# A change to a kernel

A Trainium2 kernel in raw Bass. Each change is traced through the code before it is run; then its result is given, and at the end why.

## The inputs

From the reference program:

~~~python
D_MODEL = 1024
BATCH = 1
SEQ = 1024
DEPTH = 2
DEC_BATCH = 8
DEC_SEQ = 1
PAST_LEN = 2048
PAGE_SIZE = 128
A_HEADS = 4
A_DK = 128
A_DV = 128
HGRN_CHUNK = 64
B_HEADS = 8
B_KV_HEADS = 2
B_GROUP = B_HEADS // B_KV_HEADS
B_HD = 64
L_CMP = 32
D_CMP = 16
CMP_HID = 64
L_SLC = 64
N_SEL = 16
WINDOW = 512
Q_BLOCK = 128
SEL_FORCE = 1e9
CONV_DIM = D_MODEL
CONV_W = 3
D_FF = 2816
EPS = 1e-6
N_A = (DEPTH + 1) // 2
N_C = DEPTH // 2
AB_MIX = A_HEADS * A_DV + B_HEADS * B_HD
KV_W = 2 * B_KV_HEADS * B_HD
AB_SPLIT = (A_HEADS * A_DK, A_HEADS * A_DK, A_HEADS * A_DV, A_HEADS * A_DV,
            B_HEADS * B_HD, KV_W, KV_W, KV_W, 3 * B_HEADS)
AB_IN = sum(AB_SPLIT)
kernel_name = 'hgrn2_nsa_shortconv_convffn_step'
_drawn_inputs = setup_inputs
def setup_inputs(seed: int = 0) -> dict:
    key = jax.random.key(seed)
    ks = iter(jax.random.split(key, 32))
    def nrm(shape, scale):
        return jax.random.normal(next(ks), shape, jnp.float32) * scale
    def gain(shape):
        return 1.0 + nrm(shape, 0.05)
    n_pages = PAST_LEN // PAGE_SIZE
    n_used = DEC_BATCH * n_pages
    n_pool = (5 * n_used + 3) // 4
    wb = min(WINDOW, PAST_LEN)
    page_table = jax.random.permutation(next(ks), n_pool)[:n_used].reshape(DEC_BATCH, n_pages).astype(jnp.int32)
    return {
        'x_prompt': nrm((BATCH, SEQ, D_MODEL), 1.0),
        'x_sample': nrm((DEC_BATCH, DEC_SEQ, D_MODEL), 1.0),
        'cache_cmp_kv': nrm((n_pool, PAGE_SIZE, N_A, 2, B_KV_HEADS, B_HD), 1.0),
        'cache_slc_kv': nrm((n_pool, PAGE_SIZE, N_A, 2, B_KV_HEADS, B_HD), 1.0),
        'state_win_kv': nrm((N_A, DEC_BATCH, wb, 2, B_KV_HEADS, B_HD), 1.0),
        'state_hgrn': nrm((N_A, DEC_BATCH, A_HEADS, A_DK, A_DV), 0.5),
        'state_sconv': nrm((N_C, DEC_BATCH, CONV_W - 1, CONV_DIM), 1.0),
        'state_ffn': nrm((DEPTH, DEC_BATCH, CONV_W - 1, 2 * D_FF), 1.0),
        'page_table': page_table,
        'norm_mix': gain((DEPTH, D_MODEL)),
        'norm_ffn': gain((DEPTH, D_MODEL)),
        'norm_final': gain((D_MODEL,)),
        'ab_w_in': nrm((N_A, D_MODEL, AB_IN), D_MODEL ** -0.5),
        'ab_w_out': nrm((N_A, AB_MIX, D_MODEL), AB_MIX ** -0.5),
        'hgrn_lb_logits': nrm((N_A + 1, A_HEADS * A_DK), 0.5),
        'hgrn_norm': gain((N_A, A_HEADS * A_DV)),
        'cmp_pe': nrm((N_A, 2, L_CMP, B_HD), 0.5),
        'cmp_w1': nrm((N_A, 2, L_CMP * B_HD, CMP_HID), (L_CMP * B_HD) ** -0.5),
        'cmp_w2': nrm((N_A, 2, CMP_HID, B_HD), CMP_HID ** -0.5),
        'c_w_in': nrm((N_C, D_MODEL, 3 * CONV_DIM), D_MODEL ** -0.5),
        'c_conv': nrm((N_C, CONV_W, CONV_DIM), CONV_W ** -0.5),
        'c_w_out': nrm((N_C, CONV_DIM, D_MODEL), CONV_DIM ** -0.5),
        'ffn_up': nrm((DEPTH, D_MODEL, 2 * D_FF), D_MODEL ** -0.5),
        'ffn_conv': nrm((DEPTH, CONV_W, 2 * D_FF), CONV_W ** -0.5),
        'ffn_down': nrm((DEPTH, D_FF, D_MODEL), D_FF ** -0.5),
    }
def setup_inputs(seed=0):
    import zlib
    import numpy as np
    out = dict(_drawn_inputs(seed))
    spreads = {}
    factors = {}
    for name, (base, spread) in spreads.items():
        noise = np.random.default_rng([zlib.crc32(name.encode()), seed]).standard_normal(out[name].shape)
        drawn = base * np.exp(spread * noise) if base else spread * noise
        out[name] = __import__('jax').numpy.asarray(drawn.astype(out[name].dtype))
    for name, factor in factors.items():
        out[name] = (out[name] * factor).astype(out[name].dtype)
    return out
~~~

## The kernel

This version passes the check below. Parts that the changes do not touch are left out, as marked.

~~~python
from contextlib import ExitStack, contextmanager
import numpy as np
import concourse.bass as bass
from concourse import mybir
F32 = mybir.dt.float32
F16 = mybir.dt.float16
I32 = mybir.dt.int32
ALU = mybir.AluOpType
ACT = mybir.ActivationFunctionType
AX_X = mybir.AxisListType.X
ds = bass.ds
P = 128
# ... lines 13 to 17 left out
NC = T // P
# ... lines 19 to 25 left out
HB, HD = 8, 64
PAST, PAGE = 2048, 128
NPG = PAST // PAGE
NPOOL = 160
WIN = 512
CMP, STRIDE = 32, 16
NCP = T // STRIDE - 1
NCS = PAST // STRIDE - 1
NBLK = PAST // 64 + 1
STEPS = STRIDE // 2
# ... lines 36 to 42 left out
class Chain:
    def __init__(self, engine, sem):
        self.engine, self.sem, self.base, self.k = engine, sem, 0, 0
    def up(self, instruction):
        instruction.then_inc(self.sem, 1)
        self.k += 1
    def settle(self):
        self.engine.wait_ge(self.sem, self.base + self.k)
    def link(self, instruction):
        self.up(instruction)
        self.settle()
    @contextmanager
    def turns(self, count, per):
        start = self.base + self.k
        with self.engine.Fori(0, count) as i:
            self.base, self.k = i * per + start, 0
            yield i
            assert self.k == per, f"the body raises {self.k} times, not {per}"
        self.base, self.k = start + count * per, 0
# ... lines 62 to 83 left out
def program(nc, x, wk8, wdn, small, cst, hmask, s_hgrn, wgate, pages, cmp_t, slc_kt, slc_v, win_kt, win_v, state_win,
            w1, w2, pe_t, csn, bias_w, bias_s, tri, table, table_c, s_ff, w_ff, s_sc, w_sc,
            o_y, o_hgrn_p, o_hgrn_s, o_cmp_p, o_slc_p, o_win_p, o_cmp_s, o_slc_s, o_win_s, o_sc, o_ff):
    with ExitStack() as ctx:
        def sb(name, shape, dt=F32):
            return ctx.enter_context(nc.sbuf_tensor(name, shape, dt))
        def sem(name):
            return ctx.enter_context(nc.semaphore(name))
# ... lines 92 to 94 left out
        R = sb("R", [P, 31900])
# ... lines 96 to 99 left out
        pg = sb("pg", [1, NB * NPG], I32)
# ... lines 101 to 120 left out
        VH = reg(o + 10248, NC + 2, P)
        AM = reg(o + 11528, 2, (LEV + 1) * P)
        AT = reg(o + 13576, 2, P)
        KN = reg(o + 13832, 2, P)
        OT = reg(o + 14088, TT)
        S = reg(o + 15120, P)
        EE = reg(o + 15248, NC)
        VMs = reg(o + 11528, NB, P)[0:NB]
        WG = sb("WG", [P, KD, 3 * HB])
        HM = sb("HM", [P, LEV + 1, P])
        KVT = reg(8256, 4, TT)
        VSL, VWN = reg(12384, NC, P), reg(13408, NC, P)
        SNT = reg(14432, 6, P)
        GT = reg(15200, NC + 1, 3 * HB)
# ... lines 135 to 141 stand in the diff
        KCP, VCP = reg(28736, P), reg(29888, P)
        TMP = reg(30672, 512)[0:64]
        HID = [reg(n, 512)[0:64] for n in (31184, 14432)]
        W2 = reg(31696, 2, HD)[0:64]
        PB = reg(31824, 2)[0:64]
        PEX = reg(31828, 2, CMP)
        PBT = reg(31892, 2, 2)[0:64]
        QB = reg(30016, NB, NB * HB)
        KW = hT[:, :, :].rearrange("p a b -> p (a b)")[:, 0:NB * WIN].rearrange("p (b n) -> p b n", b=NB)
        VW = hT[:, :, :].rearrange("p a b -> p (a b)")[:, NB * WIN:2 * NB * WIN].rearrange(
            "p (b t n) -> p b t n", b=NB, t=WIN // P)
        KB = [reg(19520 + n * PAST, PAST) for n in range(2)]
        VB = [reg(23616 + n * PAST, NPG, P) for n in range(2)]
        TRI, TA, TB = (reg(23616 + n * 1089, NBLK, NBLK)[0:64] for n in range(3))
        SX, SB = reg(15416, PAST + 1)[0:64], reg(17465, PAST + 1)[0:64]
        PTS, PTW = reg(17465, NPG, 64), reg(27712, WIN // P, 64)
# ... lines 158 to 191 left out
        HN = reg(0, KD, TT)
# ... lines 193 to 213 left out
        vm_here = sem("vm_here")
        sn_here = sem("sn_here")
        so_here = sem("so_here")
        at_here = sem("at_here")
        oc_here = sem("oc_here")
        s_here = sem("s_here")
        ot_here = sem("ot_here")
        ot_sq = sem("ot_sq")
        mix_here = sem("mix_here")
        sn_out = sem("sn_out")
        s_out = sem("s_out")
        half_used = sem("half_used")
        nat_out = sem("nat_out")
# ... lines 227 to 232 stand in the diff
        bias_in = sem("bias_in")
        tri_in = sem("tri_in")
        qb_zero = sem("qb_zero")
        qb_here = sem("qb_here")
        sx_max = sem("sx_max")
        sx_exp = sem("sx_exp")
        pc_here = sem("pc_here")
        kb_in = [sem(f"kb_in{n}") for n in range(2)]
        kb_sw = [sem(f"kb_sw{n}") for n in range(2)]
        kb_used = sem("kb_used")
        vb_in = [sem(f"vb_in{n}") for n in range(2)]
        vb_sw = [sem(f"vb_sw{n}") for n in range(2)]
        vb_used = sem("vb_used")
# ... lines 246 to 297 left out
        def wait_full(e, u, i=None, per=0):
            e.wait_ge(ps_full, at(i, per, u - 1))
        def wait_free(e, u, i=None, per=0):
            e.wait_ge(ps_free[u % 2], at(i, per // 2, u // 2))
        def wait_emptied(e, u, i=None, per=0):
            wait_free(e, u + 2, i, per)
# ... lines 304 to 316 left out
        def parts_unit(q):
            u = U_H + (q // 2) * HEAD_PS
            return U_C if q == NB else u + (17 if q % 2 else 6)
        def kv_unit(q):
            u = U_H + (q // 2) * HEAD_PS
            return U_C + 1 if q == NB else u + (19 if q % 2 else 9)
# ... lines 323 to 338 left out
        def spans(i):
            return ((1, slice((NC - 1 - i) * P, T)), (2, slice(T + (4 - min(i, 4)) * P, T + 640)),
                    (0, slice(T + 640, T + 640 + NCP)))
        def pages_of(engine, part, first, what, dst, signal, free):
            pages = [engine.value_load(pg[0:1, ds(first + n, 1)], min_val=0, max_val=NPOOL - 1) for n in part]
            free()
            for n, page in zip(part, pages):
                src = what[ds(page, 1)]
                src = src.rearrange("a p b -> p a b" if len(what.shape) == 3 else "a p k b -> p (a k) b")
                engine.dma_start(dst(n), src).then_inc(signal, 16)
        def key_page(engine, part, signals, i, b):
            pages_of(engine, part, i * (2 * NPG) + b * NPG, slc_kt,
                     lambda j: KB[b].unsqueeze(1)[:, :, j * P:(j + 1) * P], signals[b],
                     lambda: engine.wait_ge(kb_used, at(i, 2, b + 1)))
        def value_page(engine, part, signals, i, b):
            pages_of(engine, part, i * (2 * NPG) + b * NPG, slc_v, lambda j: VB[b][:, j:j + 1, :], signals[b],
                     lambda: engine.wait_ge(vb_used, at(i, 2, b + 1)))
        SP_PART, ACT_PART, POOL_PART = range(0, 5), range(5, 10), range(10, NPG)
# ... lines 357 to 367 left out
        def split_high(act, c, i=None, per=0, width=D):
            n = c % 2
            act.wait_ge(w_in[n], at(i, 8 * per, 16 * ((W_M + c) // 2 + 1)))
            act.activation(W2H[:, n, 0, 0:width], W[:, n, 0:width], ACT.Copy, scale=UNIT).then_inc(wh_here, 1)
        def split_low(dve, c, i=None, per=0, width=D):
            n = c % 2
            dve.wait_ge(wh_here, at(i, per, c + 1))
            dve.scalar_tensor_tensor(W2H[:, n, 1, 0:width], W[:, n, 0:width], UNIT, W2H[:, n, 0, 0:width],
                                     ALU.mult, ALU.subtract).then_inc(w_split, 1)
        @block.sync
        def _(sp):
            for k in range(KD):
                sp.dma_start(xT[:, k, :], x[:, k, :]).then_inc(x_in[k], 16)
            sp.dma_start(cs[:, :, :], cst).then_inc(c_in, 16)
            sp.dma_start(sm[:, :], small).then_inc(c_in, 16)
            sp.dma_start(HM[:, :, :], hmask).then_inc(c_in, 16)
            sp.dma_start(WG[:, :, :], wgate).then_inc(c_in, 16)
            sp.dma_start(pg[:, :], pages).then_inc(c_in, 16)
# ... lines 386 to 402 stand in the diff
                    wait_full(sp, U_H + h * HEAD_PS + k)
                    sp.dma_start(W[:, w % 2, 0:D], wk8[w + 2]).then_inc(w_in[w % 2], 16)
                wait_full(sp, parts_unit(2 * h))
                pages_in(2 * h + 1)
                if h + 1 < HA:
                    wait_full(sp, parts_unit(2 * h + 1))
                    pages_in(2 * h + 2)
            for n in range(6):
                wait_full(sp, kv_tile[n])
                sp.dma_start(W[:, n % 2, 0:D], wk8[W_KV + n + 2]).then_inc(w_in[n % 2], 16)
            wait_full(sp, U_G)
            sp.wait_ge(mix_here, HA)
            sp.dma_start(CSN, csn).then_inc(vec_in, 16)
            sp.dma_start(BW, bias_w).then_inc(vec_in, 16)
# ... lines 417 to 431 left out
            def after_tiles(name, index, following):
                c, n = STEP[name], PLAN_N[name]
                with sp.Fori(0, n // 2 - 1) as i:
                    for k in range(2):
                        sp.wait_ge(w_split, at(i, 2, c + k + 1))
                        sp.dma_start(W[:, k, 0:D].unsqueeze(1),
                                     wk8[ds(i * 2 + (index + 2 + k), 1)].rearrange("a p n -> p a n")
# ... lines 439 to 442 left out
            def after_down(name, chunks, following):
                c = STEP[name]
                with sp.Fori(0, KD - 1) as i:
                    for k in range(2):
                        sp.wait_ge(w_split, at(i, 2, c + k + 1))
                        sp.dma_start(W[:, k, :].unsqueeze(1), chunks[ds(i * 2 + 2 + k, 1)].rearrange("a p n -> p a n")
# ... lines 449 to 485 left out
            sp.wait_ge(snat_out, 16 * 6)
            sp.wait_ge(win_copied, 16)
            sp.wait_ge(sn_out, 16 * 5)
            sp.wait_ge(s_out, 16 * 5)
        @block.gpsimd
        def _(pool):
            pool.memset(eps[:, 0:1], EPS).then_inc(ps_free[0], 1)
            pool.memset(eps[:, 1:2], 0.0).then_inc(ps_free[1], 1)
            pool.memset(eps[:, 2:3], 0.0).then_inc(acc_here, 2)
            pool.memset(eps[:, 3:4], 0.0).then_inc(sn_out, 16)
            pool.memset(eps[:, 4:5], 0.0).then_inc(s_out, 16)
            pool.memset(eps[:, 5:6], 0.0).then_inc(st_here, 2)
            pool.memset(eps[:, 6:7], 0.0).then_inc(z_here, 1)
# ... lines 499 to 509 stand in the diff
                    g = G[:, lev, :].rearrange("p (n t m) -> p n t m", t=2, m=1 << lev)
                    q = QT[:, 0:T].rearrange("p (n t m) -> p n t m", t=2, m=1 << lev)
                    k = KT[:, 0:T].rearrange("p (n t m) -> p n t m", t=2, m=1 << lev)
                    pool.wait_ge(exp_here, h * (LEV + 2) + lev + 2)
                    pool.tensor_tensor(g[:, :, 0, :], g[:, :, 0, :], k[:, :, 0, :], ALU.mult)
                    pool.tensor_tensor(g[:, :, 1, :], g[:, :, 1, :], q[:, :, 1, :], ALU.mult).then_inc(g_here, 1)
                pool.wait_ge(s_here, h * (NC + 1) + 1)
# ... lines 517 to 522 stand in the diff
            wait_full(pool, U_S - 1)
            pool.memset(QB, 0.0).then_inc(qb_zero, 1)
            samples(pool, key_page, POOL_PART, kb_sw)
            pool.wait_ge(rank_done, 1)
            samples(pool, value_page, POOL_PART, vb_sw)
            wait_full(pool, U_S + 7)
            for k in range(HA):
                pool.tensor_copy(H2[:, k, 0, :], mix[:, k, :]).then_inc(mix_hi, 1)
                pool.wait_ge(mix_hi, k + 1)
                pool.tensor_tensor(H2[:, k, 1, :], mix[:, k, :], H2[:, k, 0, :], ALU.subtract).then_inc(mix_a, 1)
            def ffn_rows(tiles, pairs):
                with pool.Fori(0, KF // 2) as i:
                    for p in range(2):
                        for n in range(2):
# ... lines 537 to 539 left out
                            o18 = FO[:, ds(t, 1), :]
# ... lines 541 to 543 left out
                            pool.tensor_copy(smp[:, :, :, 0], FS[:, ds(t, 1), 1, :]).then_inc(st_here, 1)
                        row = Z2[:, ds(i * 2 + p, 1), :, :]
# ... lines 546 to 556 left out
            with pool.Fori(0, KD // 2) as i:
                for n in range(2):
                    t = i * 2 + n
                    pool.wait_ge(u_here, at(i, 2, 2 * KF + n + 1))
                    o18 = CO[:, ds(t, 1), :]
# ... lines 562 to 564 left out
                    pool.tensor_copy(smp[:, :, :, 0], CSS[:, ds(t, 1), 1, :]).then_inc(st_here, 1)
                    row = Z2[:, ds(t, 1), :, :]
# ... lines 567 to 573 left out
        def _(act):
# ... lines 575 to 590 left out
            def parts_out(q):
                u = parts_unit(q)
                wait_full(act, u)
                if q:
                    wait_emptied(act, parts_unit(q - 1))
                hid = bank(u)[64:128]
                if q == 0:
                    act.activation(PBT.rearrange("p k r -> p (k r)"), hid[:, 1, 0:4], ACT.Copy)
                m = 512 if q < NB else 256
                act.activation(TMP[:, 0:m], hid[:, 0, 0:m], ACT.Copy).then_inc(tmp_here, 1)
            def hidden(q):
                cols = NCS if q < NB else NCP
                wait_emptied(act, parts_unit(q))
                h = HID[q % 2][:, 0:4 * cols].rearrange("p (k c) -> p k c", k=2)
                act.activation(h[:, 0, :], h[:, 0, :], ACT.Silu, bias=PB[:, 0:1])
                act.activation(h[:, 1, :], h[:, 1, :], ACT.Silu, bias=PB[:, 1:2]).then_inc(hid_here, 1)
            def compressed(q):
                cols = NCS if q < NB else NCP
                u = kv_unit(q)
                wait_full(act, u)
                kv = bank(u)
                act.activation(KC[:, q, 0:cols] if q < NB else KCP[:, 0:cols], kv[:, 0, 0:cols], ACT.Copy)
                act.activation(VC[0:cols, q, :] if q < NB else VCP[0:cols], kv[0:cols, 1, 0:P], ACT.Copy
                               ).then_inc(ps_free[u % 2], 1)
            for h in range(HA):
                u = U_H + h * HEAD_PS
                wait_full(act, u)
                act.activation(three(FT), wide(u), ACT.Sigmoid).then_inc(ps_free[u % 2], 1)
                act.wait_ge(f_here, h + 1)
                act.activation(AL, FT, ACT.Ln).then_inc(la_here, 1)
                wait_full(act, u + 1)
                act.activation(three(QT), wide(u + 1), ACT.Copy).then_inc(ps_free[(u + 1) % 2], 1)
                act.wait_ge(a_here, (h + 1) * NC)
                act.activation(QE, AL[:, 0:T], ACT.Exp).then_inc(exp_here, 1)
                for lev in range(LEV):
                    act.wait_ge(diff_here, h * (LEV + 1) + lev + 1)
                    act.activation(G[:, lev, :], G[:, lev, :], ACT.Exp).then_inc(exp_here, 1)
                act.wait_ge(diff_here, (h + 1) * (LEV + 1))
                act.activation(KE, KE, ACT.Exp).then_inc(exp_here, 1)
                wait_full(act, u + 2)
                act.activation(three(VT), wide(u + 2), ACT.Copy).then_inc(ps_free[u % 2], 1)
                wait_full(act, u + 3)
                act.activation(three(mix[:, ds(h, 1), :].rearrange("p a n -> p (a n)")), wide(u + 3), ACT.Sigmoid
                               ).then_inc(ps_free[(u + 1) % 2], 1)
                wait_full(act, u + 4)
                act.activation(three(mix[:, ds(h + HA, 1), :].rearrange("p a n -> p (a n)")), wide(u + 4), ACT.Copy,
                               scale=HD ** -0.5).then_inc(ps_free[u % 2], 1)
                wait_full(act, u + 5)
                v = bank(u + 5)
                for n in range(2):
                    act.activation(VH[:, 4 * n:4 * n + 4, :], v[:, n, :].rearrange("p (a b) -> p a b", b=P), ACT.Copy)
                act.activation(VH[0:NB, NC:NC + 2, :], v[0:NB, 2, 0:2 * P].rearrange("p (a b) -> p a b", b=P),
                               ACT.Copy).then_inc(ps_free[(u + 1) % 2], 1)
                parts_out(2 * h)
                hidden(2 * h)
                act.wait_ge(sn_here, h + 1)
                act.dma_start(o_hgrn_s[:, ds(h, 1)].rearrange("b a k v -> k (b a) v"), SN).then_inc(sn_out, 16)
                compressed(2 * h)
                for c in range(NC):
                    act.wait_ge(oc_here, h * NC + c + 1)
                    act.activation(OT[:, c * P:(c + 1) * P], PS[:, 6, 0:P], ACT.Copy).then_inc(ot_here, 1)
                act.wait_ge(s_here, (h + 1) * (NC + 1))
                act.dma_start(o_hgrn_p[ds(h, 1)].rearrange("a k v -> k a v"), S.unsqueeze(1)).then_inc(s_out, 16)
                wait_emptied(act, att_unit(u, NC - 1))
                act.wait_ge(ot_here, (h + 1) * NC)
                act.activation(G[:, 0, 0:T], OT[:, 0:T], ACT.Square)
                act.activation(G[:, 1, 0:NB], OT[:, T:TT], ACT.Square).then_inc(ot_sq, 1)
                parts_out(2 * h + 1)
                wait_full(act, u + 18)
                act.activation(G[:, 2, :], bank(u + 18)[:, 0:2, :].rearrange("p a b -> p (a b)"), ACT.Sqrt,
                               bias=eps[:, 0:1])
                act.activation(G[:, 3, 0:NB], bank(u + 18)[:, 2, 0:NB], ACT.Sqrt,
                               bias=eps[:, 0:1]).then_inc(ps_free[(u + 18) % 2], 1)
                hidden(2 * h + 1)
                compressed(2 * h + 1)
            act.wait_ge(sn_out, 16 * (HA + 1))
            kv_out = (o_cmp_p[:, 0], o_cmp_p[:, 1], o_slc_p[:, 0], o_slc_p[:, 1], o_win_p[:, 0], o_win_p[:, 1])
            kv_out_s = (o_cmp_s[:, 0], o_cmp_s[:, 1], o_slc_s[:, 0], o_slc_s[:, 1], o_win_s[:, WIN - 1, 0],
# ... lines 669 to 672 left out
            def hold(n):
                wait_full(act, kv_tile[n])
                act.activation(three(held[n]), wide(kv_tile[n]), ACT.Copy).then_inc(ps_free[kv_tile[n] % 2], 1)
            def turn(n):
                u = kv_turn[n]
                wait_full(act, u)
                act.activation(turned[n], bank(u)[:, 0:2, :].rearrange("p a b -> p (a b)"), ACT.Copy)
                act.activation(SNT[0:NB, n, :], bank(u)[0:NB, 2, 0:P], ACT.Copy).then_inc(ps_free[u % 2], 1)
                wait_emptied(act, u)
                rows = turned[n].rearrange("p (c d) -> p c d", d=P)
                if n >= 4:
                    rows = rows[:, NC - WIN // P:]
                act.dma_start(kv_out[n].rearrange("(c p) d -> p c d", p=P), rows).then_inc(nat_out, 16)
                act.dma_start(kv_out_s[n], SNT[0:NB, n, :]).then_inc(snat_out, 16)
            hold(0)
            act.wait_ge(mix_here, HA)
            for n in range(1, 6):
                hold(n)
# ... lines 691 to 719 left out
            def heads_out(pair):
                i, j = pair // HA, pair % HA
                act.wait_ge(pv_full, 2 * pair + 2)
                act.activation(mix[:, HA + j, i * P:(i + 1) * P], PS[:, 6, 0:P], ACT.Copy).then_inc(pv_free, 1)
            def second(n, i, j, half):
                if half == 0 and n:
                    heads_out(n // 2 - 1)
                for g in range(groups[i]):
                    m = len(blocks(i)[4 * g:4 * g + 4])
                    act.wait_ge(t_full, group_at[n] + g + 1)
                    act.activation(PT[:, half, 4 * g * P:(4 * g + m) * P],
                                   PS[:, TURN_BANKS[(group_at[n] + g) % 3], 0:m * P], ACT.Copy).then_inc(t_free, 1)
# ... lines 732 to 737 left out
            for k in range(HA, 2 * HA):
                act.activation(H2[:, k, 0, :], mix[:, k, :], ACT.Copy).then_inc(mix_hb, 1)
            def squares(k, n, norm, i):
                act.wait_ge(acc_here, at(i, 2, KD * norm + n + 1))
                act.activation(SQ[n].unsqueeze(1), xT[:, ds(k, 1), :], ACT.Square).then_inc(sq_here, 1)
            def after_norm(norm):
                u = PLAN[f"norm{norm}"][0]
                roots(norm, u)
                if norm < 4:
                    for k in range(KD):
                        act.wait_ge(t_here, KD * (norm - 1) + k + 1)
                        act.activation(H2[:, k, 0, :], HN[:, k, :], ACT.Copy).then_inc(hi_here, 1)
# ... lines 750 to 775 left out
            def ffn_up(name, tiles, pairs):
                u, c = PLAN[name][0], STEP[name]
                def turn(i, widths):
                    for p in range(2):
                        for n in range(2):
# ... lines 781 to 786 left out
                            act.activation(three(U[n][:, 2:2 + TT]), wide(t), ACT.Copy, scale=1 / UNIT).then_inc(u_here, 1)
                            act.activation(three(Y[n]), wide(t), ACT.Copy, scale=FWD[:, ds(i * 4 + k, 1)]
# ... lines 789 to 792 left out
                        act.activation(Z2[:, ds(i * 2 + p, 1), 0, :], Y[0].unsqueeze(1), ACT.Copy).then_inc(zhi_here, 1)
# ... lines 794 to 796 left out
            def last_tap(n, sent):
                act.wait_ge(up_in, 16 * sent)
                act.activation(FWD, FW[:, :, 2], ACT.Copy, scale=1 / UNIT).then_inc(fwd_here, 1)
# ... lines 800 to 805 left out
            with act.Fori(0, KD // 2) as i:
                for n in range(2):
# ... lines 808 to 811 left out
                    act.activation(three(Y[0]), wide(v), ACT.Copy, scale=1 / UNIT).then_inc(ps_free[v % 2], 1)
# ... lines 813 to 817 left out
                    act.activation(Z2[:, ds(i * 2 + n, 1), 0, :], Y[1].unsqueeze(1), ACT.Copy).then_inc(cy_hi, 1)
# ... lines 819 to 823 left out
        def _(dve):
            own = Chain(dve, dve_done)
            def one_over(norm, u):
                for m in range(TN):
# ... lines 828 to 831 left out
                    own.up(dve.reciprocal(three(RS)[:, m, :], three(RS)[:, m, :]))
                own.settle()
            dve.memset(ACC, 0.0).then_inc(dve_done, 1)
            own.k += 1
            dve.wait_ge(c_in, 16 * 5)
            lg = sm[:, NORMS * KD:NORMS * KD + 8].rearrange("p (a h) -> p a h", a=2)
            own.link(dve.tensor_tensor(lb[:, 0, :], lg[:, 0, :], lg[:, 1, :], ALU.max))
# ... lines 839 to 841 left out
            own.link(dve.tensor_tensor(lb[:, 0, :], lb[:, 1, :], lb[:, 2, :], ALU.add))
            own.link(dve.reciprocal(lb[:, 0, :], lb[:, 0, :]))
            own.link(dve.tensor_tensor(lb[:, 3, :], lb[:, 1, :], lb[:, 0, :], ALU.mult))
            own.link(dve.tensor_scalar(lb[:, 4, :], lb[:, 3, :], -1.0, 1.0, ALU.mult, ALU.add))
# ... lines 846 to 853 left out
            def parts_sum(q):
                u = parts_unit(q)
                hid = bank(u)[0:64]
                dve.wait_ge(tmp_here, q + 1)
                if q >= 2:
                    wait_full(dve, kv_unit(q - 2))
# ... lines 860 to 863 left out
                dve.tensor_tensor(
                    HID[q % 2][:, 0:4 * n].rearrange("p (a n) -> p a n", a=4),
                    hid[:, 0, 0:m].rearrange("p (a n) -> p a n", a=4)[:, :, 0:n],
                    TMP[:, 0:m].rearrange("p (a n) -> p a n", a=4)[:, :, 1:n + 1], ALU.add).then_inc(ps_free[u % 2], 1)
            for h in range(HA):
                u = U_H + h * HEAD_PS
                wait_emptied(dve, u)
                dve.tensor_scalar(FT, FT, lb[:, 4, ds(h, 1)], lb[:, 3, ds(h, 1)], ALU.mult, ALU.add
# ... lines 872 to 932 left out
                own.link(dve.reciprocal(G[:, 3, 0:NB], G[:, 3, 0:NB]))
                gain = sm[:, ds(h + (NORMS * KD + 8), 1)]
                own.up(dve.scalar_tensor_tensor(OT[:, 0:T], OT[:, 0:T], gain, G[:, 2, :], ALU.mult, ALU.mult))
                own.link(dve.scalar_tensor_tensor(OT[:, T:TT], OT[:, T:TT], gain, G[:, 3, 0:NB], ALU.mult, ALU.mult))
                m = mix[:, ds(h, 1), :].rearrange("p a n -> p (a n)")
                dve.tensor_tensor(m, m, OT, ALU.mult).then_inc(mix_here, 1)
            def pairs(k):
                wait_emptied(dve, kv_tile[k])
                dve.tensor_copy(XP[0:64, k, 0:T], KVT[0:64, k, 0:T])
                dve.tensor_copy(XP[64:128, k, 0:T - STEPS], KVT[0:64, k, STEPS:T])
                dve.tensor_copy(XP[0:64, k, T:2 * T], KVT[64:128, k, 0:T])
                dve.tensor_copy(XP[64:128, k, T:2 * T - STEPS], KVT[64:128, k, STEPS:T]).then_inc(xp_here, 1)
# ... lines 945 to 951 left out
            for half in range(2):
                rows = slice(64 * half, 64 * half + 64)
                for j in range(HA):
                    ins = dve.tensor_copy(qf[rows, j + 4 * half:j + 4 * half + 72 * (NB - 1) + 1:72],
                                          mix[rows, HA + j, T:TT])
# ... lines 957 to 962 left out
            own.link(dve.tensor_reduce(GS, G24.rearrange("p (h c) -> p c h", c=3), AX_X, ALU.add))
# ... lines 964 to 973 left out
            own.link(dve.reciprocal(RI[:, 0:1], DS[:, 0:1]))
# ... lines 975 to 980 left out
            own.link(dve.reciprocal(RI[:, 2:3], DS[:, 2:3]))
# ... lines 982 to 987 left out
            own.link(dve.memset(SCO[:, 0:1], 1e9))
            own.link(dve.memset(SCO[:, NBLK - 2:NBLK], 1e9))
# ... lines 990 to 992 left out
            own.up(dve.tensor_tensor(TA, other, mine, ALU.is_gt))
            own.link(dve.tensor_tensor(TB, other, mine, ALU.is_equal))
            own.link(dve.tensor_tensor(TB, TB, TRI, ALU.mult))
            own.link(dve.tensor_tensor(TA, TA, TB, ALU.add))
            own.link(dve.tensor_reduce(RANK, TA, AX_X, ALU.add))
# ... lines 998 to 1000 left out
            sb3 = SB[:, 0:PAST].rearrange("p (b n) -> p b n", n=64)
            own.link(dve.tensor_tensor(sb3, sb3, SELB[:, 0:NBLK - 1].unsqueeze(2).to_broadcast([64, NBLK - 1, 64]), ALU.add))
# ... lines 1003 to 1007 left out
            dve.tensor_tensor(SX[:, PAST:PAST + 1], d[0:64, 2, 0:1], SB[:, PAST:PAST + 1], ALU.add)
            dve.tensor_tensor(SX[:, 0:1024], d[0:64, 0:2, :].rearrange(flat), SB[:, 0:1024], ALU.add
                              ).then_inc(ps_free[U_S % 2], 1)
            dve.tensor_tensor(SX[:, 1024:PAST], e[0:64, 0:2, :].rearrange(flat), SB[:, 1024:PAST], ALU.add
# ... lines 1012 to 1016 left out
            own.link(dve.reciprocal(RI[:, 1:2], DS[:, 1:2]))
            own.link(dve.tensor_scalar(SX, SX, RI[:, 1:2], GS[:, 1:2], ALU.mult, ALU.mult))
            dve.wait_ge(sw_here, 1)
            own.up(dve.tensor_scalar(T8[:, 0, :], B8, SX[:, PAST:PAST + 1], None, ALU.mult))
# ... lines 1021 to 1026 left out
            for part, src in ((0, PS[:, 6, 0:128]), (1, bank(U_S + 7)[:, 0, 0:192])):
                own.up(dve.tensor_reduce(OB2[:, part, :], src.rearrange("p (a c) -> p c a", c=64), AX_X, ALU.add))
            own.settle()
            own.link(dve.tensor_tensor(OB, OB2[:, 0, :], OB2[:, 1, :], ALU.add))
# ... lines 1031 to 1034 left out
            own.k += 1
# ... lines 1036 to 1073 left out
            for n in range(2):
                own.up(dve.memset(U[n][:, 0:2], 0.0))
            own.settle()
# ... lines 1077 to 1082 left out
            def add_tile(u, k, n, norm, i):
                wait_full(dve, u + n, i, 2)
                t = xT[:, ds(k, 1), :].rearrange("p a (n m) -> p (a n) m", n=TN)
# ... lines 1086 to 1089 left out
            def normed(norm):
                one_over(norm, PLAN[f"norm{norm}"][0])
                for k in range(KD):
                    to = HN if norm < 4 else hT
                    dve.scalar_tensor_tensor(to[:, k, :], xT[:, k, :], sm[:, norm * KD + k:norm * KD + k + 1], RS,
# ... lines 1095 to 1099 left out
            def residual(name, norm):
                u, c = PLAN[name][0], STEP[name]
                own.link(dve.memset(ACC, 0.0))
# ... lines 1103 to 1107 left out
            def down_residual(name, norm, last=False):
                u, c = PLAN[name][0], STEP[name]
                own.link(dve.memset(ACC, 0.0))
# ... lines 1111 to 1120 left out
            def taps(y, row, old, weight, last=None):
                own.up(dve.scalar_tensor_tensor(y[:, 0:T], row[:, 1:1 + T], weight(1), y[:, 0:T], ALU.mult, ALU.add))
                own.link(dve.scalar_tensor_tensor(y[:, T:TT], old(1), weight(1), y[:, T:TT], ALU.mult, ALU.add))
                own.up(dve.scalar_tensor_tensor(y[:, 0:T], row[:, 0:T], weight(0), y[:, 0:T], ALU.mult, ALU.add))
                ins = dve.scalar_tensor_tensor(y[:, T:TT], old(0), weight(0), y[:, T:TT], ALU.mult, ALU.add)
                if last is None:
                    own.link(ins)
                else:
                    ins.then_inc(last, 1)
            def ffn_up(name, tiles, pairs):
                u, c = PLAN[name][0], STEP[name]
                def turn(i, widths):
                    for p in range(2):
                        for n in range(2):
# ... lines 1135 to 1138 left out
                            taps(Y[n], U[n], lambda r: FS[:, ds(i * 4 + t, 1), r, :].rearrange("p a b -> p (a b)"),
                                 lambda r: FW[:, ds(i * 4 + t, 1), r], None if n else y_here)
                        dve.wait_ge(silu_here, at(i, 2, pairs + p + 1))
                        dve.tensor_tensor(Y[0], Y[0], Y[1], ALU.mult).then_inc(zm_here, 1)
                with own.turns(KF // 2 - 1, 14) as i:
# ... lines 1144 to 1152 left out
            with own.turns(KD // 2, 8) as i:
                for n in range(2):
# ... lines 1155 to 1165 left out
                    dve.tensor_scalar(Y[1], U[n][:, 2:2 + TT], CSW[:, ds(t, 1), 2], None, ALU.mult
                                      ).then_inc(ps_free[(v + 1) % 2], 1)
                    wait_emptied(dve, v + 1, i, 6)
                    taps(Y[1], U[n], lambda r: CSS[:, ds(t, 1), r, :].rearrange("p a b -> p (a b)"),
                         lambda r: CSW[:, ds(t, 1), r])
# ... lines 1171 to 1180 left out
        def _(pe):
# ... lines 1182 to 1186 left out
                    pe.matmul(wide(u)[:, m, :], mean_d, ACC[:, m * TW:(m + 1) * TW], start=True, stop=True
                              ).then_inc(ms_here if m < TN - 1 else ps_full, 1)
            def tile(u, w, src, i=None, up=0, wp=0, ready=0):
                wait_free(pe, u, i, up)
                pe.wait_ge(w_in[w % 2], at(i, 8 * wp, 16 * (w // 2 + 1)))
                for k in range(KD):
                    if ready:
                        pe.wait_ge(h_here, ready + k)
                    for m in range(TN):
                        ins = pe.matmul(wide(u)[:, m, :], W[:, w % 2, k * P:(k + 1) * P],
                                        src[:, k, m * TW:(m + 1) * TW], start=(k == 0), stop=(k == KD - 1))
                ins.then_inc(ps_full, 1)
            def parts(q):
                u = parts_unit(q)
# ... lines 1201 to 1212 stand in the diff
                                      start=(n == 0), stop=(n == STEPS - 1))
                cols = 256 if q < NB else 128
                for k in range(2):
                    for n in range(STEPS):
                        ins = pe.matmul(ps[:, 0, cols * k:cols * k + cols], W1[:, k, n, :],
                                        x[:, k, n] if q < NB else XP[:, k, n:n + STRIDE * 127 + 1:STRIDE],
                                        start=(n == 0), stop=(n == STEPS - 1))
                ins.then_inc(ps_full, 1)
            def kv(q):
                u, cols = kv_unit(q), NCS if q < NB else NCP
                wait_free(pe, u)
                pe.wait_ge(hid_here, q + 1)
                ps = bank(u)
                h = HID[q % 2][:, 0:4 * cols].rearrange("p (k h n) -> p k h n", k=2, h=2)
# ... lines 1227 to 1232 left out
            for h in range(HA):
# ... lines 1234 to 1252 left out
                def att(c):
# ... lines 1254 to 1256 left out
                    tok = slice(c * P, (c + 1) * P)
# ... lines 1258 to 1270 left out
                for c in range(NC):
# ... lines 1272 to 1274 left out
                    tok = slice(c * P, (c + 1) * P)
# ... lines 1276 to 1307 left out
            for c in range(NC + 1):
                tok = slice(c * P, min((c + 1) * P, TT))
# ... lines 1310 to 1374 left out
            for t in range(NPG):
# ... lines 1376 to 1384 left out
            for b in range(NB):
                pe.wait_ge(vb_in[b % 2], HW_PAGES * (b // 2 + 1))
                pe.wait_ge(vb_sw[b % 2], SW_PAGES * (b // 2 + 1))
                for t in range(NPG):
                    ins = pe.matmul(ps[:, 0, b * 8:b * 8 + 8], VB[b % 2][:, t, :], PTS[:, t, b * 8:b * 8 + 8],
                                    start=(t == 0), stop=(t == NPG - 1))
# ... lines 1391 to 1393 left out
            def first(n, i, j, half):
                rows = slice(64 * half, 64 * half + 64)
                q = mix[rows, HA + j, i * P:(i + 1) * P]
# ... lines 1397 to 1400 left out
                for cols, key, src in (slc, 0, 2), (win, max(0, i - 4) * P, 3):
                    lo = cols.start
                    while lo < cols.stop:
                        end = min(cols.stop, (lo // 512 + 1) * 512)
                        pe.matmul(psf[:, lo:end], q, KVT[rows, src, key:key + end - lo], start=True, stop=True)
                        lo, key = end, key + end - lo
                pe.matmul(psf[:, cmp], q, KCP[rows, 0:NCP], start=True, stop=True).then_inc(sc_full, 1)
            def second(n, i, j, half):
                bl = blocks(i)
                rows = slice(64 * half, 64 * half + 64)
                def values(g):
# ... lines 1412 to 1414 left out
                    for b, (kind, t, _) in enumerate(bl[4 * g:4 * g + 4]):
                        p = PT[:, half, (4 * g + b) * P:(4 * g + b + 1) * P]
                        if kind == "cmp":
                            v, p = VCP[0:NCP, rows], p[0:NCP]
                        else:
                            v = (VSL if kind == "slc" else VWN)[:, t, rows]
                        ins = pe.matmul(PS[rows, 6, 0:P], v, p, start=(g == b == 0),
# ... lines 1422 to 1449 left out
            def stage(name, src, ready):
# ... lines 1451 to 1475 left out
            stage("mix_out", H2, lambda f: pe.wait_ge(*((mix_a, f + 1) if f < HA else (mix_b, f - HA + 1))))
            norm(PLAN["norm1"][0], 1)
            stage("up0", H2, normed(1))
            down("down0", 0)
            norm(PLAN["norm2"][0], 2)
            stage("conv_in", H2, normed(2))
            stage("conv_out", Z2, lambda f: pe.wait_ge(cy_here, f + 2))
            norm(PLAN["norm3"][0], 3)
            stage("up1", H2, normed(3))
            down("down1", KF)
            norm(PLAN["norm4"][0], 4)
def kernel(**inputs):
    import concourse.bacc as bacc
    from concourse.bass_utils import run_bass_kernel_spmd as run
    a = {k: np.asarray(v) for k, v in inputs.items()}
    r = np.arange
    def columns(w, cols):
        k = w.shape[0] // P
        return w[:, cols].reshape(k, P, len(cols)).transpose(1, 0, 2).reshape(P, -1)
    def feature(v):
        v = v.reshape(v.shape[:-1] + (-1, P))
        return np.moveaxis(v, (-1, -2), (0, 1))
    ab, ab_out = a["ab_w_in"][0], a["ab_w_out"][0]
    pair = [np.concatenate([j * HD + r(HD), (j + HA) * HD + r(HD)]) for j in range(HA)]
# ... lines 1500 to 1503 left out
    mixed = np.concatenate([r(HA * P)] + [HA * P + p for p in pair])
    chunks += [columns(ab_out[mixed], n * P + r(P)) for n in range(KD)]
    hidden = np.stack([r(KF), KF + r(KF)], 1).reshape(-1)
    up = [[columns(a["ffn_up"][n], t * P + r(P)) for t in hidden] for n in range(2)]
    three = np.stack([r(KD), KD + r(KD), 2 * KD + r(KD)], 1).reshape(-1)
    chunks += up[0] + [columns(a["c_w_in"][0], t * P + r(P)) for t in three]
    chunks += [columns(a["c_w_out"][0], t * P + r(P)) for t in range(KD)] + up[1]
    down = [[columns(a["ffn_down"][n][h * KH * P:(h + 1) * KH * P], t * P + r(P)) for t in range(KD) for h in range(2)]
            for n in range(2)]
    x = np.concatenate([a["x_prompt"][0], a["x_sample"][:, 0]])
    small = np.concatenate([feature(v) for v in (
        a["norm_mix"][0], a["norm_ffn"][0], a["norm_mix"][1], a["norm_ffn"][1], a["norm_final"],
        a["hgrn_lb_logits"][0], a["hgrn_lb_logits"][1], a["hgrn_norm"][0])], 1)
    s, t = np.meshgrid(r(P), r(P), indexing="ij")
    cst = np.zeros((P, 4, P), np.float32)
    cst[:, 0], cst[:, 1], cst[:, 2], cst[:, 3] = np.eye(P), 1 / D, 1 / P, 1
    hmask = np.zeros((P, LEV + 1, P), np.float32)
    hmask[:, 0] = np.eye(P)
# ... lines 1522 to 1526 left out
    csn = np.zeros((P, 330), np.float32)
    csn[0:64, 0:64] = row[:, None] // HA == row[None] // HA
    start, block = r(NCS)[:, None] * STRIDE, r(NBLK)[None] * 64
    csn[0:NCS, 64:97] = (start < block + 64) & (start + CMP > block)
    by_row = slope[row % HB][:, None]
    csn[0:64, 97:97 + NCS] = -by_row * (PAST - (start[:, 0] + CMP - 1))[None]
    csn[0:64, 224:232] = row[:, None] // HB == r(NB)[None]
    csn[0:NB, 232:296] = row[None] // HB == r(NB)[:, None]
    csn[0:64, 296:320] = row[:, None] % HB == r(3 * HB)[None] // 3
    csn[:, 320:328] = -slope
    csn[:, 328] = r(P) >= CMP - 1
    bias_w = (-by_row * (WIN - r(WIN + 1))[None]).astype(np.float32)
    bias_w[:, 0] = -FAR
    bias_s = (-by_row * (PAST - r(PAST + 1))[None]).astype(np.float32)
    tri = np.broadcast_to((r(NBLK)[None] < r(NBLK)[:, None]).astype(np.float32), (64, NBLK, NBLK))
    far = lambda dist, keep: np.where(keep, dist, FAR).astype(np.float32)
    dist = r(P)[:, None] - (r(T) - (T - P))[None]
    dist_w = r(P)[:, None] - (r(640) - 512)[None]
    table = np.concatenate([far(dist, dist >= 0), far(dist_w, (dist_w >= 0) & (dist_w < WIN))], 1)
    dist_c = (r(NC) * P)[None, :, None] + r(P)[:, None, None] - (r(64) * STRIDE + CMP - 1)[None, None]
# ... lines 1547 to 1568 stand in the diff
        "s_sc": rows_t(a["state_sconv"][0]), "w_sc": feature(a["c_conv"][0]),
    }
    made = {
        "o_y": (P, KD, TT), "o_hgrn_p": (HA, P, P), "o_hgrn_s": (NB, HA, P, P), "o_cmp_p": (T, 2, P), "o_slc_p": (T, 2, P),
        "o_win_p": (WIN, 2, P), "o_cmp_s": (NB, 2, P), "o_slc_s": (NB, 2, P), "o_win_s": (NB, WIN, 2, P),
        "o_sc": (P, KD, 2 * (NB + 1)), "o_ff": (2, P, 2 * KF, 2 * (NB + 1)),
    }
    nc = bacc.Bacc("TRN2", target_bir_lowering=False, num_devices=1)
    arrays = {n: np.ascontiguousarray(v) for n, v in given.items()}
    args = [nc.dram_tensor(n, v.shape, mybir.dt.from_np(v.dtype), kind="ExternalInput").ap() for n, v in arrays.items()]
    args += [nc.dram_tensor(n, v, F32, kind="ExternalOutput").ap() for n, v in made.items()]
    program(nc, *args)
    o = run(nc, [arrays], core_ids=[0]).results[0]
    y = o["o_y"].transpose(2, 1, 0).reshape(TT, D)
    def last_rows(v, order=None):
        if order is not None:
            back = np.empty_like(v)
            back[:, order] = v
            v = back
        v = v.transpose(2, 1, 0).reshape(2 * (NB + 1), -1)
        return v[:2][None], v[2:].reshape(NB, 2, -1)
    sc_p, sc_s = last_rows(o["o_sc"])
    ff = [last_rows(o["o_ff"][n], hidden) for n in range(2)]
    kv = (2, 2, HD)
    return (
        y[:T][None], y[T:][:, None],
        o["o_cmp_p"].reshape(1, T, 1, *kv), o["o_slc_p"].reshape(1, T, 1, *kv), o["o_win_p"].reshape(1, 1, WIN, *kv),
        o["o_hgrn_p"][None, None], sc_p[None], np.stack([f[0] for f in ff]),
        o["o_cmp_s"].reshape(NB, 1, 1, *kv), o["o_slc_s"].reshape(NB, 1, 1, *kv), o["o_win_s"].reshape(1, NB, WIN, *kv),
        o["o_hgrn_s"][None], sc_s[None], np.stack([f[1] for f in ff]),
    )
~~~

## The check

Each version is built for the chip and then run in the instruction-level simulator with its race detector on. The run must end, and the outputs must be finite and agree with the reference within bounds. A version can fail by a data race, a semaphore race, a deadlock, NaN or inf, wrong values, a read of memory that it has not written, or a refusal by the build. The simulator fills memory that was never written with NaN and refuses most reads of bytes that still belong to an earlier tile.

## Change 1, to the kernel above

~~~diff
--- before.py
+++ after.py
@@ -135,7 +135,8 @@
         NAT = reg(15416, 4, T)
         VX = reg(27712, TT)
         xf = xT[:, :, :].rearrange("p a b -> p (a b)")
-        XC = xf[:, 0:2 * PAST].rearrange("p (j c) -> p j c", j=NPG)
+        XC = xf[:, 0:2 * PAST].rearrange("p (j k c) -> p j k c", j=NPG, k=2)
+        XS = xf[:, 0:2 * PAST].rearrange("p (r i s) -> p r i s", i=2, s=STEPS)
         XP = xf[:, 0:2 * XPW].rearrange("p (k n) -> p k n", k=2)
         W1 = xf[:, 4160:6208].rearrange("p (k n m) -> p k n m", k=2, n=STEPS)
         KC, VC = (xf[:, n:n + NB * P].rearrange("p (b n) -> p b n", b=NB) for n in (6208, 7232))
@@ -227,6 +228,8 @@
         snat_out = sem("snat_out")
         w1_in = sem("w1_in")
         xc_in = sem("xc_in")
+        side_own = sem("side_own")
+        sides_here = sem("sides_here")
         pb_here = sem("pb_here")
         vec_in = sem("vec_in")
         win_in = sem("win_in")
@@ -386,17 +389,22 @@
             for w in range(2):
                 sp.dma_start(W[:, w, 0:D], wk8[w]).then_inc(w_in[w], 16)
             sp.dma_start(W2, w2).then_inc(w1_in, 16)
-            sp.dma_start(PEX, pe_t).then_inc(w1_in, 16)
+            sp.dma_start(PEX[0:64], pe_t).then_inc(w1_in, 16)
+            sp.dma_start(PEX[64:128, :, 0:CMP - STEPS], pe_t[:, :, STEPS:CMP]).then_inc(w1_in, 16)
             def pages_in(q):
                 with sp.Fori(0, NPG // 4) as j:
                     for n in range(4):
                         page = sp.value_load(pg[0:1, ds(j * 4 + (q * NPG + n), 1)], min_val=0, max_val=NPOOL - 1)
-                        sp.dma_start(XC[:, ds(j * 4 + n, 1), :], cmp_t[ds(page, 1)].rearrange("a p k b -> p (a k) b")
-                                     ).then_inc(xc_in, 16)
+                        sp.dma_start(XC[:, ds(j * 4 + n, 1)].rearrange("p j k c -> p (j k) c"),
+                                     cmp_t[ds(page, 1)].rearrange("a p k b -> p (a k) b")).then_inc(xc_in, 16)
             sp.wait_ge(h_here, KD)
             sp.wait_ge(c_in, 16 * 5)
             pages_in(0)
-            sp.dma_start(W1, w1).then_inc(w1_in, 16)
+            w1s = w1.rearrange("d (k r i s) m -> d k r i s m", k=2, r=2, i=2)
+            for n in range(2):
+                for k in range(2):
+                    for r in range(2):
+                        sp.dma_start(W1[64 * n:64 * n + 64, k, :, 64 * r:64 * r + 64], w1s[:, k, r, n]).then_inc(w1_in, 16)
             for h in range(HA):
                 for k in range(HEAD_TILES):
                     w = W_H + h * HEAD_TILES + k
@@ -499,11 +507,35 @@
             pool.memset(eps[:, 7:8], 0.0).then_inc(cy_here, 1)
             pool.memset(eps[:, 8:9], 0.0).then_inc(kb_used, 2)
             pool.memset(eps[:, 9:10], 0.0).then_inc(vb_used, 2)
+            own = Chain(pool, side_own)
+            def sides(q):
+                if q >= 2:
+                    wait_full(pool, kv_unit(q - 2))
+                if q:
+                    wait_emptied(pool, parts_unit(q - 1))
+                pool.wait_ge(xc_in, 16 * NPG * (q + 1))
+                hold = [v.rearrange("p (r s) -> p r s", s=STEPS) for v in (HID[q % 2], TMP)]
+                for n in range(2):
+                    rows = [slice(64 * (2 * n + m), 64 * (2 * n + m) + 64) for m in range(2)]
+                    for m in range(2):
+                        own.up(pool.tensor_copy(hold[m], XS[64:128, rows[m], 0]))
+                    own.settle()
+                    for m in range(2):
+                        own.up(pool.tensor_copy(XS[64:128, rows[m], 0], XS[0:64, rows[m], 1]))
+                    own.settle()
+                    for m in range(2):
+                        ins = pool.tensor_copy(XS[0:64, rows[m], 1], hold[m])
+                        if n == 0:
+                            own.up(ins)
+                ins.then_inc(sides_here, 1)
+            sides(0)
             for h in range(HA):
                 u = U_H + h * HEAD_PS
                 pool.dma_start(SL, s_hgrn[:, ds(h, 1)].rearrange("b a k v -> k (b a) v")).then_inc(sl_in, 16)
                 pool.wait_ge(f_here, h + 1)
                 pool.tensor_tensor(KT, ones[:, 0:1].to_broadcast([P, TT]), FT, ALU.subtract).then_inc(k_here, 1)
+                if h:
+                    sides(2 * h)
                 pool.wait_ge(k_here, h + 1)
                 wait_emptied(pool, u + 1)
                 for lev in range(LEV):
@@ -517,6 +549,7 @@
                 pool.tensor_tensor(QE, QE, QT[:, 0:T], ALU.mult)
                 pool.wait_ge(exp_here, (h + 1) * (LEV + 2))
                 pool.tensor_tensor(KE, KE, KT[:, 0:T], ALU.mult).then_inc(g_here, 1)
+                sides(2 * h + 1)
                 pool.wait_ge(sn_here, h + 1)
             pool.dma_start(o_win_s[:, 0:WIN - 1], state_win[:, 1:WIN]).then_inc(win_copied, 16)
             pool.wait_ge(c_in, 16 * 5)
@@ -1201,12 +1234,12 @@
                 wait_free(pe, u)
                 ps = bank(u)
                 if q < NB:
-                    pe.wait_ge(xc_in, 16 * NPG * (q + 1))
-                    x = XC.rearrange("p j (k h n s) -> p k s h j n", k=2, h=2, s=STEPS)
+                    pe.wait_ge(sides_here, q + 1)
+                    x = XC.rearrange("p j k (n h s) -> p k s h j n", h=2, s=STEPS)
                 else:
                     pe.wait_ge(xp_here, 2)
                 if q == 0:
-                    pe.wait_ge(w1_in, 16 * 3)
+                    pe.wait_ge(w1_in, 16 * 11)
                     for k in range(2):
                         for n in range(STEPS):
                             pe.matmul(ps[:, 1, 2 * k:2 * k + 2], W1[:, k, n, :], PEX[:, k, n:n + STRIDE + 1:STRIDE],
@@ -1547,22 +1580,17 @@
     table_c = far(dist_c, dist_c >= 0)
     def rows_t(v):
         return feature(v).transpose(0, 1, 3, 2)
-    w1 = a["cmp_w1"][0].reshape(2, 2, 2, STEPS, HD, 64).transpose(2, 4, 0, 3, 1, 5).reshape(P, 2, STEPS, P)
-    pe_t = np.zeros((2, HD, 2, CMP), np.float32)
-    pe_t[0] = a["cmp_pe"][0].transpose(2, 0, 1)
-    pe_t[1, :, :, 0:CMP - STEPS] = pe_t[0, :, :, STEPS:]
+    w1 = a["cmp_w1"][0].reshape(2, CMP, HD, 64).transpose(2, 0, 1, 3).reshape(HD, 2 * CMP, 64)
     win = a["state_win_kv"][0].reshape(NB, WIN, 2, P)
     cmp_pool, slc_pool = (a[n].reshape(NPOOL, PAGE, 2, P) for n in ("cache_cmp_kv", "cache_slc_kv"))
     given = {
         "x": feature(x).transpose(0, 1, 2), "wk8": np.stack(chunks), "wdn": np.stack([np.stack(d) for d in down]),
         "small": small, "cst": cst, "hmask": hmask, "s_hgrn": a["state_hgrn"][0],
         "wgate": columns(ab, 3328 + r(24)).reshape(P, KD, 24), "pages": a["page_table"].reshape(1, -1),
-        "cmp_t": cmp_pool.reshape(NPOOL, PAGE // STRIDE, 2, STEPS, 2, 2, HD).transpose(0, 2, 6, 4, 5, 1, 3).reshape(
-            NPOOL, P, 1, 4 * HD),
-        "slc_kt": slc_pool[:, :, 0].transpose(0, 2, 1), "slc_v": slc_pool[:, :, 1],
+        "cmp_t": cmp_pool.transpose(0, 3, 2, 1), "slc_kt": slc_pool[:, :, 0].transpose(0, 2, 1), "slc_v": slc_pool[:, :, 1],
         "win_kt": win[:, :, 0].transpose(2, 0, 1),
         "win_v": win[:, :, 1].reshape(NB, WIN // P, P, P).transpose(2, 0, 1, 3), "state_win": win,
-        "w1": w1, "w2": a["cmp_w2"][0].transpose(1, 0, 2), "pe_t": pe_t.reshape(P, 2, CMP),
+        "w1": w1, "w2": a["cmp_w2"][0].transpose(1, 0, 2), "pe_t": a["cmp_pe"][0].transpose(2, 0, 1),
         "csn": csn, "bias_w": bias_w, "bias_s": bias_s, "tri": tri, "table": table, "table_c": table_c,
         "s_ff": np.stack([rows_t(a["state_ffn"][n])[:, hidden] for n in range(2)]),
         "w_ff": np.stack([feature(a["ffn_conv"][n])[:, hidden] for n in range(2)]),
~~~

### Trace

**Step 1. Hunks in order.**
1. `XC` becomes `[p, j, k, c]`, 16×2×128. `XS` is a second view of the same 4096 columns, `(r i s)` with r=256, i=2, s=8.
2. New semaphores `side_own` and `sides_here`.
3. SP: `PEX` arrives in two DMAs, the page destination is reshaped, and `W1` arrives in eight DMAs on `w1_in`.
4. Pool: `sides(q)` swaps halves of `XS` through `HID[q % 2]` and `TMP`. `sides(0)` runs before the heads, and `sides(2h)` after `KT` for h≥1.
5. Pool: `sides(2 * h + 1)` runs after the `KE` product.
6. PE: the `xc_in` wait becomes `sides_here`, the view of `XC` changes, and `w1_in` is awaited at 16*11.
7. Host: `w1`, `pe_t` and `cmp_t` take new layouts.

**Step 2. Page layout.** The old partition was (i, d) and the free order (k, h, n, s). The new `cmp_pool.transpose(0, 3, 2, 1)` gives partition (h, d) and free (k, token), with token = n*16 + i*8 + s. In `XS`, r=(j,k,n). The rotation puts `XS[64:128, r, 0]` (head 1, i=0) in the hold, moves `XS[0:64, r, 1]` (head 0, i=1) into it, then puts the hold in `XS[0:64, r, 1]`. Afterwards the partition half is i and the middle index is the head. PE reads `(n h s)` with h as that index, giving h, j, n = 2·16·8 = 256 columns in the old order. The values match.

**Step 3. Coverage and shapes.** `rows` for n=0 are 0:64 and 64:128; for n=1 they are 128:192 and 192:256, so all 256. Each copy is [64,64,8]; each hold is 512 columns as [64,64,8]. Every copy is SBUF to SBUF, starts at partition 0 or 64 and takes its partitions from dim 0. Pool touches no PSUM.

**Step 4. Do the grouped patterns build?** The source `a p k b -> p (a k) b` now merges a (size 1, stride 32768) with k (size 2, stride 128). The passing code has `FS[:, ds(i * 4 + t, 1), r, :].rearrange("p a b -> p (a b)")`, where the leading size-1 dim also has a stride that does not match. That merge already builds. In the destination, j stride 256 = 2·128.

**Step 5. Weights.** Old `W1` is partition (i,d), free (k, s, (r,m)), with CMP index r*16+i*8+s. The new host array is (64, 64, 64), split `(k r i s)` so that s=8. `w1s[:, k, r, n]` is [64,8,64], as is `W1[64n:64n+64, k, :, 64r:64r+64]`. Eight DMAs tile all of W1. Increments on `w1_in`: 1 (W2) + 2 (PEX) + 8 = 11, which is the waited 16*11.

**Step 6. Is an unwritten part of PEX read?** Columns 24..31 of partitions 64..127 are no longer written; the old host array had zeros there. The printed reader is `PEX[:, k, n:n + STRIDE + 1:STRIDE]`, columns n and n+16 with n≤7, hence at most 23. The second DMA writes 0:24, so the gap is not read.

**Step 7. Counts inside `sides`.** n=0: two ups, settle at 2; two, settle at 4; two more give 6. n=1: settle at 8, then at 10; its last pair adds none to `side_own`. Eight calls reach 80, and all increments come from Pool in order. The Trainium skill's GPSIMD reference warns that one Q7 core may start the next instruction while another still writes. The hold is written from rows 64..127 into rows 0..63 and read two copies later, but the first settle lies between. The second settle stands between the read of `XS[0:64, rows, 1]` and its overwrite.

**Step 8. Hold reuse between n=0 and n=1.** The n=0 third pair reads the holds and the n=1 first pair writes them with no settle between. Is that a race? It is write after read on one queue, and both the reading copy's output and the writing copy's output lie in partitions 0..63. If a core serves the rows it outputs, the same core does both in order. The n=1 write is also two instructions behind its reader: hold[0] is read by the first of the third pair, with hold[1]'s read between. No value is consumed early. How the detector treats same-queue write after read is not stated, so some risk stays.

**Step 9. The unsignalled copy.** For n=1, m=0 has no increment and m=1 carries `sides_here`. The passing Pool code does the same with g half 0 before the `g_here` increment, and with the `QE` product before `KE`. All eight Q7 cores must finish the last copy before it completes, each having done its own earlier share.

**Step 10. Holds against other engines.** `TMP` was read by DVE `parts_sum(q-1)`, whose add raises `ps_free`; `wait_emptied(pool, parts_unit(q - 1))` covers it. `HID[q%2]` was read by PE `kv(q-2)`; `wait_full(pool, kv_unit(q - 2))` covers it. Later writers, ACT `parts_out(q)` and DVE `parts_sum(q)`, follow PE unit `parts_unit(q)`, which follows `sides_here`. Could HID[1] at 14432 hold another tenant in mid-head? Its declaration sits below the `o` block if `o` is 15416, which would end EE exactly at TMP's 30672. The lines below it are left out, so nothing is claimed from them.

**Step 11. XC against DMA.** Pool waits `xc_in` at 256(q+1). SP starts `pages_in(q + 1)` only after `wait_full(sp, parts_unit(q))`, behind PE's reads, behind `sides_here`. No increment for q+1 can meet the wait for q. PE's order after the DMA is transitive through Pool. `XS` ends at column 4096 and `W1` starts at 4160.

**Step 12. Deadlock?** `sides(0)` follows all the memsets that seed semaphores; it needs pages 0, which need `h_here` and `c_in`, neither from Pool's head code. `sides(1)` needs unit U_H+6 emptied and pages 1; PE's parts(0) needs `sides_here` 1, already given. `sides(2)` needs kv unit U_H+9 and parts unit U_H+17 emptied; parts(1) at +17 needs `sides_here` 2, raised in head 0. The last, `sides(7)`, needs kv_unit(5) = head 2's unit 19, then parts_unit(6) emptied, both earlier than parts(7). No cycle appears among printed lines. For q=NB, PE still uses `xp_here`.

**Step 13. Weighing.** Layout, counts, gap columns and waits close. The riskiest new access is Pool's write to `TMP` and `HID`; `wait_full(pool, kv_unit(q - 2))` and `wait_emptied(pool, parts_unit(q - 1))` close it across engines. The unsettled hold reuse on Pool's own queue is the residual doubt, with unseen tenants of 14432 behind it. The forecast is a pass.

Verdict before the run: it passes the check (chance of passing: 77 in 100).

### Result

The version failed with a data race.

~~~text
RaceCondition: Single-core race (core 0)
WRITE(R) without proper synchronization with prior op READ(R) which is Pool instruction #19, but this WRITE is only synchronized with Pool instructions through #18.
Prior Instruction I-1822 :  PL TensorCopy wait:S[side_own]>=4 out=[dt.float32@xT_set+8:[[8256, 64], [16, 64], [1, 8]]] in=[dt.float32@R_set+31184:[[31900, 64], [1, 512]]]  update:S[side_own]++1
Current Instruction I-1824 :  PL TensorCopy out=[dt.float32@R_set+31184:[[31900, 64], [1, 512]]] in=[dt.float32@xT_set+530432:[[8256, 64], [16, 64], [1, 8]]]  update:S[side_own]++1
~~~

## Trying a fix

Step 8 names this reuse and wrongly excuses it. I-1822, Pool #19, reads `HID[0]` at `R_set+31184`; I-1824 rewrites it, synchronized only through #18. Queue order leaves that write unprotected. Pool must wait for `side_own` 6 before n=1; calls are already separated by `sides_here`, PE and `ps_free`.

~~~diff
--- before.py
+++ after.py
@@ -528,4 +528,6 @@
                         if n == 0:
                             own.up(ins)
+                    if n == 0:
+                        own.settle()
                 ins.then_inc(sides_here, 1)
             sides(0)
~~~

The third pair of n=0 already raises `side_own` to 6 in the first call, so the added settle covers the reads of both `HID[q % 2]` and `TMP` before n=1 rewrites them. The total stays at 10 per call, and every awaited increment is issued earlier, so no deadlock is added. The remaining risk is an unseen tenant of 14432 or a later fault that the early stop hid. Chance of passing: 85 in 100.

The patched version failed with a data race.

~~~text
RaceCondition: Serialization hazard (Pool instruction with Q7 core 4 reading SBUF partitions 64-79 then Pool instruction with Q7 core 0 reading SBUF partitions 64-79): the earlier instruction is Pool instruction #45 and engine Pool is only synchronized with Pool instructions through #29 when the current instruction issues; two Q7 cores both reading, or both writing, the same 16 SBUF partitions at the same time can corrupt data and hang the Pool engine (seen on trn2 hardware). Make the Pool engine wait for the earlier instruction's completion before it issues the current one.
Earlier instruction:
I-1862 :  PL TensorTensor wait:S[exp_here]>=9 out=[dt.float32@R_set+24640:[[31900, 128], [1, 1024]]] in=[dt.float32@R_set+24640:[[31900, 128], [1, 1024]], dt.float32@R_set+10320:[[31900, 128], [1, 1024]]] op=AluOpType.mult  update:S[g_here]++1
Current instruction:
[cut]
~~~

### A second try, on top of the first

The first fault is gone and the run reaches another that it hid. The wait `exp_here` 9 equals (h+1)*(LEV+2), so LEV is 7 and I-1862, #45, is head 0's `KE` product. Counting back 1 `QE` and 14 `G` products makes #29 `KT`, covered by `k_here`. The current instruction is cut, but the next Pool compute is the first copy of `sides(1)`. It starts at partition 64, so core 0 reads 64-79 while core 4 may still read them for `KE`. The change's call `sides(2 * h + 1)` set this off. A wait for `g_here`, raised LEV+1 times per head, supplies completion. `sides(2 * h)` has the same slip after `KT`: `wait_ge(k_here, h + 1)` stands below it and must precede it.

~~~diff
--- before.py
+++ after.py
@@ -537,7 +537,7 @@
                 pool.wait_ge(f_here, h + 1)
                 pool.tensor_tensor(KT, ones[:, 0:1].to_broadcast([P, TT]), FT, ALU.subtract).then_inc(k_here, 1)
+                pool.wait_ge(k_here, h + 1)
                 if h:
                     sides(2 * h)
-                pool.wait_ge(k_here, h + 1)
                 wait_emptied(pool, u + 1)
                 for lev in range(LEV):
@@ -552,4 +552,5 @@
                 pool.wait_ge(exp_here, (h + 1) * (LEV + 2))
                 pool.tensor_tensor(KE, KE, KT[:, 0:T], ALU.mult).then_inc(g_here, 1)
+                pool.wait_ge(g_here, (h + 1) * (LEV + 1))
                 sides(2 * h + 1)
                 pool.wait_ge(sn_here, h + 1)
~~~

Both full-height products now complete before a copy that starts at partition 64. Inside `sides`, settles separate the shifted pairs, and the last pair starts at partition 0 on both sides, which matches the cores of the products that follow. Pool awaits only increments it has already issued: 8 on `g_here` and 1 on `k_here` per head. The risk left is a raise of `g_here` in unprinted lines, or a foreign tenant of `HID[1]`. Chance of passing: 82 in 100.

The patched version passed the check.

The pass confirms the three waits together: the settle after n=0, `k_here` ahead of `sides(2 * h)`, and `g_here` ahead of `sides(2 * h + 1)`. None of the last try's two was tested alone, and the patched version was not run on a chip. The last two waits cure the core hazard, and the change stays whole. The settle answers the checker's race, which a chip would likely not meet. The last two waits give up overlap between `KT` or `KE` and the copies. The last try called both full-height instructions products, but `KT` is no product: its operation is `ALU.subtract`.

## Why change 1 failed

The first rule comes from the first message: for this race detector, a write by a Pool compute instruction needs a wait or an explicit drain that covers an earlier compute read of the same bytes, even on one queue.

A chip would likely be unharmed by that reuse (not run). The read of the hold and its overwrite both start at partition 0, so the same Q7 core serves the same lanes. The GPSIMD reference in the Trainium skill says a core starts the next instruction after finishing its share of the last. The objection is the checker's.

The second rule is different. Pool's cores are counted from an operand's start partition, so after a full-height instruction a copy that starts at 64 hands the same partitions to another core. Queue order does not hold that core back, and the hazard is real on trn2.

Before the change the pages arrived in the layout that PE reads, so Pool had no such copies. Its compute instructions in the head loop all started at partition 0, which gave each partition one core throughout.

The trace in hindsight. Step 8 went wrong in its verdict. It found the exact pair, then excused it by core ownership and by "two instructions behind its reader". Distance on a queue is not synchronization, and the check was a race detector.

Step 7 had the evidence. Its counts reach 6, yet the next settle is at 8, after the new hold writes. The first `own.settle()` also separates reads of `XS[64:128, rows[m], 0]` from their overwrite, and the second does so for `XS[0:64, rows[m], 1]`. Step 7 credited the first only with ordering the hold's write before its read. It also put that read "two copies later"; each hold is read four copies after it is written, which is two pairs later.

Step 8's core reasoning still bears on the chip for the hold, but it was asked of that pair alone. Step 3 noted that copies start at partition 0 or 64, and step 9 spoke of each core's own earlier share. No step asked which core had served partitions 64 to 79 in the `KT` or `KE` instruction just before a call of `sides`. That question finds the second fault, which the patched version mends at both calls inside the head loop.

Step 13 said that the waits close, which is false for both faults, and it ranked the cross-engine accesses as riskiest. Step 10's waits closed those, and both faults lay on Pool's own queue.

To carry over. When a looped Pool sequence reuses a scratch buffer, check for a wait from the last read of one trip to the first write of the next. Under this race detector, queue order on Pool does not cover a compute instruction's write after an earlier compute read of the same bytes, even where the same Q7 core serves both. Also compare the start partitions of Pool compute instructions that have between them no wait or explicit drain that covers the earlier one, neighbours or not: where different cores would both read, or both write, the same partitions, the later instruction must wait for the earlier one's completion.
